# How the DRAM tensor handles reach the stages of the hybrid decode kernel: a dictionary replaces the attribute holder

A Trainium2 kernel in raw Bass, reviewed for correctness before it was run.

## The reference

~~~python
import jax, jax.numpy as jnp
from jax import lax
import numpy as np
D_MODEL = 1024
BATCH = 1
SEQ = 2048
DEPTH = 1
DEC_BATCH = 8
DEC_SEQ = 8
PAST_LEN = 4096
PAGE_SIZE = 128
D_CONV = D_MODEL // 2
CONV_WIDTH = 3
N_HEADS = 8
HEAD_DIM = 64
N_KV_HEADS = 2
GROUP = N_HEADS // N_KV_HEADS
D_ATT = N_HEADS * HEAD_DIM
D_KV = N_KV_HEADS * HEAD_DIM
N_IDX_HEADS = 8
IDX_DIM = 64
TOPK_MAX = 256
Q_BLOCK = 128
EPS = 1e-6
NEG = -1e30
IN_SIZES = (D_CONV, D_CONV, D_CONV, D_CONV, D_ATT, D_KV, D_KV, D_ATT,
            N_IDX_HEADS * IDX_DIM, IDX_DIM, N_IDX_HEADS, D_MODEL, D_MODEL)
D_IN = sum(IN_SIZES)
kernel_name = "hybrid_conv_dsa_gated_decode_step"
def rmsnorm(x, g):
    xf = x.astype(jnp.float32)
    y = xf * lax.rsqrt(jnp.mean(xf * xf, axis=-1, keepdims=True) + EPS)
    return (y * g.astype(jnp.float32)).astype(x.dtype)
def split_cols(h):
    idx, acc = [], 0
    for s in IN_SIZES[:-1]:
        acc += s
        idx.append(acc)
    return jnp.split(h, idx, axis=-1)
def alibi_slopes():
    h = jnp.arange(N_HEADS, dtype=jnp.float32) + 1.0
    return jnp.exp2(-8.0 * h / N_HEADS).reshape(N_KV_HEADS, GROUP)
def short_conv(u, prev, conv_w):
    T = u.shape[1]
    up = jnp.concatenate([prev.astype(u.dtype), u], axis=1)
    y = conv_w[0] * up[:, 0:T]
    for j in range(1, CONV_WIDTH):
        y = y + conv_w[j] * up[:, j:j + T]
    return y, up[:, T:]
def indexer_select(qi, wi, kidx, q_pos, k_sel):
    L = kidx.shape[1]
    s = jnp.einsum('bqhd,bsd->bqhs', qi, kidx)
    s = jnp.einsum('bqhs,bqh->bqs', jax.nn.relu(s), wi).astype(jnp.float32)
    k_pos = jnp.arange(L)
    s = jnp.where(k_pos[None, None, :] <= q_pos[None, :, None], s, -jnp.inf)
    _, sel = lax.top_k(s, k_sel)
    return sel
def sparse_attend(q, kg, vg, sel, q_pos):
    B, Tq = q.shape[0], q.shape[1]
    s = jnp.einsum('bqhgd,bqkhd->bqhgk', q, kg).astype(jnp.float32) * (HEAD_DIM ** -0.5)
    dist = (q_pos[None, :, None] - sel).astype(jnp.float32)
    s = s - alibi_slopes()[None, None, :, :, None] * dist[:, :, None, None, :]
    valid = (sel <= q_pos[None, :, None])[:, :, None, None, :]
    p = jax.nn.softmax(jnp.where(valid, s, NEG), axis=-1).astype(vg.dtype)
    o = jnp.einsum('bqhgk,bqkhd->bqhgd', p, vg)
    return o.reshape(B, Tq, D_ATT)
def gather_rows(a, ix):
    return jax.vmap(lambda aa, ii: aa[ii])(a, ix)
def prompt_attention(q, k, v, qi, wi, kidx):
    B, S = q.shape[0], q.shape[1]
    k_sel = min(TOPK_MAX, S // 4)
    qb = min(Q_BLOCK, S)
    nb = S // qb
    def block(i):
        start = i * qb
        q_b = lax.dynamic_slice_in_dim(q, start, qb, axis=1)
        qi_b = lax.dynamic_slice_in_dim(qi, start, qb, axis=1)
        wi_b = lax.dynamic_slice_in_dim(wi, start, qb, axis=1)
        q_pos = start + jnp.arange(qb)
        sel = indexer_select(qi_b, wi_b, kidx, q_pos, k_sel)
        return sparse_attend(q_b, gather_rows(k, sel), gather_rows(v, sel), sel, q_pos)
    out = lax.map(block, jnp.arange(nb))
    return out.transpose(1, 0, 2, 3).reshape(B, S, D_ATT)
def sample_attention(q, k_new, v_new, qi, wi, kidx_new, cache_k, cache_v, cache_kidx, page_table):
    DB, T = q.shape[0], q.shape[1]
    past = page_table.shape[1] * PAGE_SIZE
    L = past + T
    kidx_past = cache_kidx[page_table].reshape(DB, past, IDX_DIM)
    kidx_all = jnp.concatenate([kidx_past.astype(kidx_new.dtype), kidx_new], axis=1)
    q_pos = past + jnp.arange(T)
    sel = indexer_select(qi, wi, kidx_all, q_pos, min(TOPK_MAX, L // 4))
    in_past = (sel < past)[..., None, None]
    ps = jnp.minimum(sel, past - 1)
    phys = jax.vmap(lambda pt, ii: pt[ii])(page_table, ps // PAGE_SIZE)
    off = ps % PAGE_SIZE
    ns = jnp.clip(sel - past, 0, T - 1)
    kg = jnp.where(in_past, cache_k[phys, off].astype(k_new.dtype), gather_rows(k_new, ns))
    vg = jnp.where(in_past, cache_v[phys, off].astype(v_new.dtype), gather_rows(v_new, ns))
    return sparse_attend(q, kg, vg, sel, q_pos)
def layer(x, norm_gain, w_in, conv_w, w_up_conv, w_up_attn, w_out, conv_prev, attend):
    B, T = x.shape[0], x.shape[1]
    xn = rmsnorm(x, norm_gain)
    h = jnp.einsum('btd,dn->btn', xn, w_in)
    cb, cc, cu, cz, q, k, v, az, iq, ik, iw, gc, ga = split_cols(h)
    conv_y, conv_state = short_conv(cc * cu, conv_prev, conv_w)
    y_conv = cb * conv_y * jax.nn.silu(cz)
    q = q.reshape(B, T, N_KV_HEADS, GROUP, HEAD_DIM)
    k = k.reshape(B, T, N_KV_HEADS, HEAD_DIM)
    v = v.reshape(B, T, N_KV_HEADS, HEAD_DIM)
    iq = iq.reshape(B, T, N_IDX_HEADS, IDX_DIM) * (IDX_DIM ** -0.5)
    iw = iw * (N_IDX_HEADS ** -0.5)
    y_attn = attend(q, k, v, iq, iw, ik) * jax.nn.silu(az)
    m = (jax.nn.sigmoid(gc) * jnp.einsum('btc,cd->btd', y_conv, w_up_conv)
         + jax.nn.sigmoid(ga) * jnp.einsum('bta,ad->btd', y_attn, w_up_attn))
    x = x + jnp.einsum('btd,de->bte', m, w_out)
    return x, k, v, ik, conv_state
def setup_inputs(seed: int = 0) -> dict:
    key = jax.random.key(seed)
    ks = jax.random.split(key, 16)
    n_pages = PAST_LEN // PAGE_SIZE
    used = DEC_BATCH * n_pages
    n_phys = used + max(1, used // 4)
    f = jnp.float32
    x_prompt = jax.random.normal(ks[0], (BATCH, SEQ, D_MODEL), f)
    x_sample = jax.random.normal(ks[1], (DEC_BATCH, DEC_SEQ, D_MODEL), f)
    cache_k = jax.random.normal(ks[2], (DEPTH, n_phys, PAGE_SIZE, N_KV_HEADS, HEAD_DIM), f)
    cache_v = jax.random.normal(ks[3], (DEPTH, n_phys, PAGE_SIZE, N_KV_HEADS, HEAD_DIM), f)
    cache_kidx = jax.random.normal(ks[4], (DEPTH, n_phys, PAGE_SIZE, IDX_DIM), f)
    state_conv = jax.random.normal(ks[5], (DEPTH, DEC_BATCH, CONV_WIDTH - 1, D_CONV), f)
    page_table = jax.random.permutation(ks[6], n_phys)[:used].reshape(DEC_BATCH, n_pages).astype(jnp.int32)
    norm_gain = 1.0 + 0.1 * jax.random.normal(ks[7], (DEPTH, D_MODEL), f)
    w_in = jax.random.normal(ks[8], (DEPTH, D_MODEL, D_IN), f) * D_MODEL ** -0.5
    conv_w = jax.random.normal(ks[9], (DEPTH, CONV_WIDTH, D_CONV), f) * CONV_WIDTH ** -0.5
    w_up_conv = jax.random.normal(ks[10], (DEPTH, D_CONV, D_MODEL), f) * D_CONV ** -0.5
    w_up_attn = jax.random.normal(ks[11], (DEPTH, D_ATT, D_MODEL), f) * D_ATT ** -0.5
    w_out = jax.random.normal(ks[12], (DEPTH, D_MODEL, D_MODEL), f) * D_MODEL ** -0.5
    final_gain = 1.0 + 0.1 * jax.random.normal(ks[13], (D_MODEL,), f)
    return {"x_prompt": x_prompt, "x_sample": x_sample, "cache_k": cache_k, "cache_v": cache_v,
            "cache_kidx": cache_kidx, "state_conv": state_conv, "page_table": page_table,
            "norm_gain": norm_gain, "w_in": w_in, "conv_w": conv_w, "w_up_conv": w_up_conv,
            "w_up_attn": w_up_attn, "w_out": w_out, "final_gain": final_gain}
def reference(x_prompt, x_sample, cache_k, cache_v, cache_kidx, state_conv, page_table,
              norm_gain, w_in, conv_w, w_up_conv, w_up_attn, w_out, final_gain):
    xp, xs = x_prompt, x_sample
    kp_l, vp_l, ip_l, cp_l, ks_l, vs_l, is_l, cs_l = [], [], [], [], [], [], [], []
    for l in range(DEPTH):
        prev_p = jnp.zeros((xp.shape[0], CONV_WIDTH - 1, D_CONV), xp.dtype)
        xp, kp, vp, ip, cp = layer(xp, norm_gain[l], w_in[l], conv_w[l], w_up_conv[l], w_up_attn[l],
                                   w_out[l], prev_p, prompt_attention)
        ck, cv, ci = cache_k[l], cache_v[l], cache_kidx[l]
        attend_s = lambda q, k, v, qi, wi, ki, ck=ck, cv=cv, ci=ci: sample_attention(
            q, k, v, qi, wi, ki, ck, cv, ci, page_table)
        xs, ks_, vs_, is_, cs = layer(xs, norm_gain[l], w_in[l], conv_w[l], w_up_conv[l], w_up_attn[l],
                                      w_out[l], state_conv[l], attend_s)
        kp_l.append(kp); vp_l.append(vp); ip_l.append(ip); cp_l.append(cp)
        ks_l.append(ks_); vs_l.append(vs_); is_l.append(is_); cs_l.append(cs)
    y_prompt = rmsnorm(xp, final_gain)
    y_sample = rmsnorm(xs, final_gain)
    return (y_prompt, y_sample,
            jnp.stack(kp_l), jnp.stack(vp_l), jnp.stack(ip_l), jnp.stack(cp_l),
            jnp.stack(ks_l), jnp.stack(vs_l), jnp.stack(is_l), jnp.stack(cs_l))
_drawn_inputs = setup_inputs
def setup_inputs(seed=0):
    import zlib
    import numpy as np
    out = dict(_drawn_inputs(seed))
    spreads = {}
    factors = {}
    for name, (base, spread) in spreads.items():
        noise = np.random.default_rng([zlib.crc32(name.encode()), seed]).standard_normal(out[name].shape)
        drawn = base * np.exp(spread * noise) if base else spread * noise
        out[name] = __import__('jax').numpy.asarray(drawn.astype(out[name].dtype))
    for name, factor in factors.items():
        out[name] = (out[name] * factor).astype(out[name].dtype)
    return out
~~~

## The kernel before

This version passed the check below.

Parts that the change does not touch are left out, as marked.

~~~python
from contextlib import ExitStack, contextmanager
import concourse.bass as bass
from concourse import mybir
F32 = mybir.dt.float32
I32 = mybir.dt.int32
ALU = mybir.AluOpType
ACT = mybir.ActivationFunctionType
AX_X = mybir.AxisListType.X
D = 1024
S = 2048
DB, DT = 8, 8
ST = DB * DT
DC = 512
NH, HD, NKV = 8, 64, 2
G = NH // NKV
NI, ID = 8, 64
PAGE, NPAGE = 128, 32
PAST = PAGE * NPAGE
TOPK = 256
EPS = 1e-6
P = 128
KC = D // P
NT = S // P
BAND = 512
NBAND = S // BAND
TPB = BAND // P
BIG = 1.0e33
MASKED = -1.0e30
TAKEN = -3.0e38
SLOPES = [2.0 ** (-8.0 * (h + 1) / NH) for h in range(NH)]
ISCALE = float(NI) ** -0.5
QSCALE = float(HD) ** -0.5
O_B, O_C, O_U, O_Z, O_Q, O_K, O_V, O_AZ, O_IQ, O_IK, O_IW, O_GC, O_GA = (
    0, 512, 1024, 1536, 2048, 2560, 2688, 2816, 3328, 3840, 3904, 3912, 4936)
KVW = 2 * NKV * HD
IKW = ID + NI
class Named:
    def __init__(self, **things):
        self.__dict__.update(things)
class Chain:
    def __init__(self, eng, sem):
        self.eng, self.sem, self.n = eng, sem, 0
    def done(self, ins):
        ins.then_inc(self.sem, 1)
        self.n += 1
        self.eng.wait_ge(self.sem, self.n)
class Stage:
    def __init__(self, nc, ctx, name):
        self.nc, self.ctx, self.name, self.sems = nc, ctx, name, []
    def sb(self, name, shape, dt=F32):
        return self.ctx.enter_context(self.nc.sbuf_tensor(f"{self.name}_{name}", shape, dt))
    def psum(self, name, shape):
        return self.ctx.enter_context(self.nc.psum_tensor(f"{self.name}_{name}", shape, F32))
    def sem(self, name):
        self.sems.append(self.ctx.enter_context(self.nc.semaphore(f"{self.name}_{name}")))
        return self.sems[-1]
    @contextmanager
    def round(self):
# ... lines 59 to 88 left out
def stage_norm(nc, c, a):
    with ExitStack() as ctx:
        m = Stage(nc, ctx, "norm")
        gain = m.sb("gain", [P, D])
        wkv = m.sb("wkv", [P, KC, KVW])
        wik = m.sb("wik", [P, KC, IKW])
# ... lines 95 to 102 left out
        ps_kv = m.psum("ps_kv", [P, 512])
        ps_kt = m.psum("ps_kt", [P, 4, P])
        (weights, squared, meaned, rooted, normed, turned, staged, kept, projected, evacuated,
         k_turned, k_kept, own) = [m.sem(n) for n in (
            "weights", "squared", "meaned", "rooted", "normed", "turned", "staged", "kept",
            "projected", "evacuated", "k_turned", "k_kept", "own")]
        own_act = m.sem("own_act")
        x_ready = [m.sem(f"x_ready{s}") for s in range(2)]
        stored = [m.sem(f"stored{s}") for s in range(2)]
        x_tiles = a.x_prompt.rearrange("b (t p) d -> (b t) p d", p=P)
        win = a.w_in.rearrange("l (k p) n -> (l p) k n", p=P)
        k_out = a.new_k_prompt.rearrange("l b (t p) h d -> (l b t) p (h d)", p=P)
        v_out = a.new_v_prompt.rearrange("l b (t p) h d -> (l b t) p (h d)", p=P)
        i_out = a.new_kidx_prompt.rearrange("l b (t p) d -> (l b t) p d", p=P)
        with m.round() as block:
            @block.sync
            def _(sp):
                sp.dma_start(gain[:], a.norm_gain[0:1, :].to_broadcast([P, D])).then_inc(weights, 16)
                sp.dma_start(wkv[:], win[:, :, O_K:O_K + KVW]).then_inc(weights, 16)
                sp.dma_start(wik[:], win[:, :, O_IK:O_IK + IKW]).then_inc(weights, 16)
                sp.wait_ge(weights, 48)
        def tiles(n, rows, dram, dst):
            with m.round() as block:
                @block.sync
                def _(sp):
                    def load(t):
                        if t >= 2:
                            sp.wait_ge(normed, t - 1)
                        sp.dma_start(x_in[0:rows, t % 2, :], dram(t)[0]).then_inc(x_ready[t % 2], 16)
                    for t in range(min(n, 2)):
                        load(t)
                    for t in range(n):
                        s = t % 2
                        sp.wait_ge(evacuated, t + 1)
                        _, ko, vo, io = dram(t)
                        sp.dma_start(ko, kv[0:rows, s, 0:P]).then_inc(stored[s], 16)
                        sp.dma_start(vo, kv[0:rows, s, P:2 * P]).then_inc(stored[s], 16)
# ... lines 140 to 170 left out
                def _(dve):
                    v = Chain(dve, own)
                    def norm(t):
# ... lines 174 to 183 left out
                        nc.vector.scalar_tensor_tensor(xn[0:rows, s, :], x_in[0:rows, s, :], st[0:rows, s, 3:4],
                                                       gain[0:rows, :], ALU.mult, ALU.mult).then_inc(normed, 1)
                    def evacuate(t):
                        s = t % 2
# ... lines 188 to 233 left out
        with nc.Fori(0, NBAND) as i:
            def dram(t):
                u = i * TPB + t
                return x_tiles[u], k_out[u], v_out[u], i_out[u]
            def dst(t):
                u = i * TPB + t
                return (c.xnT[:, :, bass.ds(u * P, P)], c.kT[:, bass.ds(u * P, P)], c.ikT[:, bass.ds(u * P, P)],
                        c.v[:, bass.ds(u * P, P)], c.iw[:, bass.ds(u * NI, NI)])
            tiles(TPB, P, dram, dst)
        def sample_dram(t):
            return (a.x_sample.rearrange("b t d -> (b t) d"), a.new_k_sample.rearrange("l b t h d -> (l b t) (h d)"),
                    a.new_v_sample.rearrange("l b t h d -> (l b t) (h d)"),
                    a.new_kidx_sample.rearrange("l b t d -> (l b t) d"))
        tiles(1, ST, sample_dram, lambda t: (c.xsT[:], c.ksT[:], c.iksT[:], c.vs[:], c.iws[:]))
def stage_prompt_attention(nc, c, a):
    with ExitStack() as ctx:
        m = Stage(nc, ctx, "attn")
        wq = m.sb("wq", [P, 2, KC, NH * HD])
        qT = m.sb("qT", [P, 2, 4, BAND])
        q_idx = m.sb("q_idx", [P, 4, P])
        q_att = m.sb("q_att", [P, G, P])
        relu = m.sb("relu", [P, 4, 512])
# ... lines 256 to 260 left out
        later = m.sb("later", [P, BAND])
        att = m.sb("att", [P, NH * HD])
        attT = m.sb("attT", [P, 4, P])
        iw = m.sb("iw", [P, NI])
        first = m.sb("first", [P, 1])
# ... lines 266 to 270 left out
        ps_p = m.psum("ps_p", [P, 2, 4, P])
        ps_o = m.psum("ps_o", [P, NH * HD])
        ps_f = m.psum("ps_f", [P, 4, P])
        (loaded, projected, kept, q_staged, tile_ready, scored, rectified, summed, masked, scaled,
         multiplied, biased, maxed, exped, turned, turned_kept, weighted, normalised, att_turned,
         att_kept, stored, own) = [m.sem(n) for n in (
            "loaded", "projected", "kept", "q_staged", "tile_ready", "scored", "rectified", "summed",
            "masked", "scaled", "multiplied", "biased", "maxed", "exped", "turned", "turned_kept",
            "weighted", "normalised", "att_turned", "att_kept", "stored", "own")]
        win = a.w_in.rearrange("l (k p) n -> (l p) k n", p=P)
        attn_out = a.attn_t.rearrange("(n p) t -> p n t", p=P)
        with m.round() as block:
            @block.sync
            def _(sp):
                for j, col in enumerate((O_IQ, O_Q)):
                    sp.dma_start(wq[:, j], win[:, :, col:col + NH * HD]).then_inc(loaded, 16)
                sp.wait_ge(loaded, 32)
        def project(b):
            with m.round() as block:
                @block.tensor
# ... lines 291 to 305 left out
        def tile(b, i):
            nch = b + 1
            L = nch * BAND
            T = i + b * TPB
            with m.round() as block:
                @block.scalar
                def _(act):
# ... lines 313 to 346 left out
                    act.wait_ge(att_turned, 1)
                    nc.scalar.activation(attT[:], ps_f[:], ACT.Copy).then_inc(att_kept, 1)
                @block.vector
                def _(dve):
# ... lines 351 to 398 left out
                    nc.vector.tensor_tensor(att[:].rearrange("p (h d) -> p h d", d=HD),
                                            ps_o[:].rearrange("p (h d) -> p h d", d=HD),
                                            rowsum[:].unsqueeze(2).to_broadcast([P, NH, HD]), ALU.mult).then_inc(normalised, 1)
                @block.tensor
                def _(pe):
# ... lines 404 to 458 left out
                def _(sp):
                    sp.wait_ge(att_kept, 1)
                    sp.dma_start(attn_out[:, :, bass.ds(T * P, P)], attT[:]).then_inc(stored, 16)
                    sp.wait_ge(stored, 16)
        for b in range(NBAND):
# ... lines 464 to 466 left out
KEYS = PAST + ST
QT = 4
TPR = PAGE // QT
def stage_sample_attention(nc, c, a):
    with ExitStack() as ctx:
        m = Stage(nc, ctx, "samp")
        k = Named()
        k.rows = m.sb("rows", [P, DB], I32)
        k.table = m.sb("table", [P, DB], I32)
        k.ints = m.sb("ints", [P, 16], I32)
        k.step8 = m.sb("step8", [P, NH], F32)
        k.low = m.sb("low", [P, 2], F32)
        k.same_t = m.sb("same_t", [P, DT])
        k.same_b = m.sb("same_b", [P, DB])
        k.later = m.sb("later", [ST, ST])
        k.newpos = m.sb("newpos", [ST, ST])
        k.slopes = m.sb("slopes", [ST, NH, DT])
        k.sel = m.sb("sel", [P, DB, ST])
        k.spread = m.sb("spread", [ST, DB, NH * DT])
        k.iq_bd = m.sb("iq_bd", [P, DB, P])
        k.q_bd = m.sb("q_bd", [P, DB, NH * DT])
        k.iw_rows = m.sb("iw_rows", [P, DB])
        k.bias = m.sb("bias", [ST, KEYS])
        k.attT = m.sb("attT", [HD, NH, ST])
        sample_scores(nc, c, a, k)
        sample_attend(nc, c, a, k)
def sample_scores(nc, c, a, o):
    (rows, table, ints, step8, low, same_t, same_b, later, newpos, slopes) = (
        o.rows, o.table, o.ints, o.step8, o.low, o.same_t, o.same_b, o.later, o.newpos, o.slopes)
    sel, spread, iq_bd, q_bd, iw_rows, bias = o.sel, o.spread, o.iq_bd, o.q_bd, o.iw_rows, o.bias
    with ExitStack() as ctx:
        m = Stage(nc, ctx, "sidx")
        kidx = m.sb("kidx", [P, DB, TPR * ID])
        with ExitStack() as inner:
            w = Stage(nc, inner, "sprj")
            wq = w.sb("wq", [P, 2, KC, NH * HD])
            qs = w.sb("qs", [P, 2, 4, ST])
            ps = w.psum("ps", [P, 8, ST])
            (tabled, loaded, stored, spread_in, ready, rowed, gathered, projected, kept, own) = [w.sem(n) for n in (
                "tabled", "loaded", "stored", "spread_in", "ready", "rowed", "gathered", "projected", "kept", "own")]
            win = a.w_in.rearrange("l (k p) n -> (l p) k n", p=P)
            with w.round() as block:
                @block.sync
                def _(sp):
                    for q in range(QT):
                        sp.dma_start(table[q::QT, :], a.page_table.rearrange("b j -> j b"),
                                     allow_slow_non_contiguous=True).then_inc(tabled, 16)
                    for b in range(DB):
                        sp.dma_start(a.iw_scratch[b].rearrange("h t -> t h"), c.iws[b * DT:(b + 1) * DT, :],
                                     allow_slow_non_contiguous=True).then_inc(stored, 16)
                    for j, col in enumerate((O_IQ, O_Q)):
                        sp.dma_start(wq[:, j], win[:, :, col:col + NH * HD]).then_inc(loaded, 16)
                    sp.wait_ge(stored, 16 * DB)
                    for half in range(2):
                        sp.dma_start(iw_rows[half * 64:half * 64 + 64, :], a.iw_scratch.rearrange("b h t -> (h t) b"),
                                     allow_slow_non_contiguous=True).then_inc(spread_in, 16)
                    sp.wait_ge(spread_in, 32)
                @block.gpsimd
                def _(pool):
                    nc.gpsimd.iota(ints[:, 0:1], [[0, 1]], base=0, channel_multiplier=1).then_inc(ready, 1)
                    nc.gpsimd.iota(ints[:, 8:16], [[1, 8]], base=0, channel_multiplier=0).then_inc(ready, 1)
                    nc.gpsimd.memset(iq_bd[:], 0.0).then_inc(ready, 1)
                    nc.gpsimd.memset(q_bd[:], 0.0).then_inc(ready, 1)
                    nc.gpsimd.memset(sel[:], 0.0).then_inc(ready, 1)
                    nc.gpsimd.memset(later[:], 0.0).then_inc(ready, 1)
                    pool.wait_ge(ready, 6)
                    nc.gpsimd.affine_select(out=later[:], in_=later[:], compare_op=ALU.is_ge, fill=MASKED, base=0,
                                            pattern=[[-1, ST]], channel_multiplier=1).then_inc(ready, 1)
                    pool.wait_ge(ready, 7)
                    v = later[:].rearrange("p (b t) -> p b t", t=DT)
                    nc.gpsimd.affine_select(out=v, in_=v, compare_op=ALU.is_ge, fill=MASKED, base=DT - 1,
                                            pattern=[[DT, DB], [0, DT]], channel_multiplier=-1).then_inc(ready, 1)
                    pool.wait_ge(rowed, 1)
                    src = a.cache_kidx.rearrange("l n (q t) d -> (l n q) (t d)", q=QT)
                    for b in range(DB):
                        pool.indirect_dma_start(kidx[:, b, :], None, src,
                                                bass.IndirectOffsetOnAxis(ap=rows[:, b:b + 1], axis=0)).then_inc(gathered, 16)
                    pool.wait_ge(gathered, 16 * DB)
                    pool.dma_reset()
                @block.tensor
                def _(pe):
                    pe.wait_ge(loaded, 32)
                    for g in range(8):
# ... lines 550 to 559 left out
                def _(dve):
# ... lines 561 to 563 left out
                    v.done(nc.vector.tensor_scalar(ints[:, 1:2], ints[:, 0:1], 3, None, ALU.bitwise_and))
                    dve.wait_ge(tabled, 16 * QT)
                    v.done(nc.vector.tensor_scalar(rows[:], table[:], float(QT), None, ALU.mult))
                    nc.vector.tensor_tensor(rows[:], rows[:], ints[:, 1:2].to_broadcast([P, DB]), ALU.add).then_inc(rowed, 1)
                    v.done(nc.vector.tensor_scalar(ints[:, 2:3], ints[:, 0:1], 7, None, ALU.bitwise_and))
                    v.done(nc.vector.tensor_scalar(ints[:, 3:4], ints[:, 0:1], 3, None, ALU.logical_shift_right))
# ... lines 570 to 573 left out
                    for b in range(DB):
                        v.done(nc.vector.tensor_copy(sel[:, b, b * DT:(b + 1) * DT], same_t[:]))
                    for h in range(NH):
                        v.done(nc.vector.tensor_scalar(slopes[:, h, :], same_t[0:ST, :], SLOPES[h], None, ALU.mult))
# ... lines 578 to 607 left out
        with m.round() as block:
# ... lines 609 to 663 left out
            def _(dve):
                v = Chain(dve, own)
                def rectify(g):
# ... lines 667 to 671 left out
                    nc.vector.tensor_scalar(relu[0:n, g % 2, 0:width], ps_i[0:n, g % 2, 0:width], 0.0,
                                            iw_rows[0:n, b:b + 1], ALU.max, ALU.mult).then_inc(rectified, 1)
                def collect(ch):
                    dve.wait_ge(summed, (ch + 1) * DB)
# ... lines 676 to 700 left out
def sample_attend(nc, c, a, o):
    rows, spread, q_bd, bias, attT = o.rows, o.spread, o.q_bd, o.bias, o.attT
    with ExitStack() as ctx:
        m = Stage(nc, ctx, "satt")
        R = NH * DT
# ... lines 706 to 712 left out
        probT = m.sb("probT", [P, 2, 8, R])
        att = m.sb("att", [R, 2, HD])
        chunk_max = m.sb("chunk_max", [R, 2, 16])
        negmax = m.sb("negmax", [R, 2])
# ... lines 717 to 720 left out
        ps_o = m.psum("ps_o", [R, P])
        ps_f = m.psum("ps_f", [HD, R])
        (indexed, staged, turned, kept, multiplied, moved, maxed, exped, p_turned, p_kept, weighted,
         normalised, att_turned, att_kept, stored, own) = [m.sem(n) for n in (
            "indexed", "staged", "turned", "kept", "multiplied", "moved", "maxed", "exped", "p_turned", "p_kept",
            "weighted", "normalised", "att_turned", "att_kept", "stored", "own")]
        k_in = [m.sem(f"k_in{u}") for u in range(2)]
        v_in = [m.sem(f"v_in{u}") for u in range(2)]
        NC = PAST // 512
        k_src = a.cache_k.rearrange("l n (q t) h d -> (l n q) (t h d)", q=QT)
        v_src = a.cache_v.rearrange("l n (q t) h d -> (l n q) (t h d)", q=QT)
        def pair(i):
            with m.round() as block:
                @block.gpsimd
                def _(pool):
                    pool.wait_ge(indexed, 1)
                    for dst, src, sems in ((keys, k_src, k_in), (values, v_src, v_in)):
                        for u in range(2):
                            pool.indirect_dma_start(dst[:, u].rearrange("p v d -> p (v d)"), None, src,
                                                    bass.IndirectOffsetOnAxis(ap=row_ids[:, u:u + 1], axis=0)
                                                    ).then_inc(sems[u], 16)
# ... lines 742 to 816 left out
                def _(act):
# ... lines 818 to 833 left out
                    for u in range(2):
# ... lines 835 to 844 left out
                        act.wait_ge(att_turned, u + 1)
                        dst = attT[:].rearrange("d h (b t) -> d h b t", t=DT)[:, :, bass.ds(i * 2 + u, 1), :]
                        nc.scalar.activation(dst, ps_f[:].rearrange("d (h t) -> d h t", t=DT).unsqueeze(2),
                                             ACT.Copy).then_inc(att_kept, 1)
                    act.wait_ge(att_kept, 2)
                @block.vector
                def _(dve):
# ... lines 852 to 865 left out
                    for u in range(2):
# ... lines 867 to 869 left out
                        for kv in range(NKV):
                            r = slice(kv * 32, kv * 32 + 32)
                            last = nc.vector.tensor_scalar(att[r, u, :], ps_o[r, kv * HD:(kv + 1) * HD],
                                                           rowsum[r, u:u + 1], None, ALU.mult)
                        last.then_inc(normalised, 1)
        with nc.Fori(0, DB // 2) as i:
            pair(i)
        with m.round() as block:
            @block.sync
            def _(sp):
                sp.dma_start(a.attn_t.rearrange("(h d) t -> d h t", d=HD)[:, :, S:S + ST], attT[:]).then_inc(stored, 16)
                sp.wait_ge(stored, 16)
def stage_gates(nc, c, a):
    with ExitStack() as ctx:
        m = Stage(nc, ctx, "gate")
        w = m.sb("w", [P, 2, 4, KC, P])
        wg = m.sb("wg", [P, 2, KC, 4 * P])
        convw = m.sb("convw", [P, 3, 4])
        p_all = m.sb("p_all", [P, 2 + S])
        p_new = m.sb("p_new", [P, DB, 2 + DT])
        u_sb = m.sb("u_sb", [P, 2, 512])
        z_sb = m.sb("z_sb", [P, 2, 512])
        y_sb = m.sb("y_sb", [P, 2, 512])
        out_sb = m.sb("out_sb", [P, 4, 512])
        ps = m.psum("ps", [P, 8, 512])
        (prev, projected, u_kept, z_kept, multiplied, gated, acted, saved, own) = [m.sem(n) for n in (
            "prev", "projected", "u_kept", "z_kept", "multiplied", "gated", "acted", "saved", "own")]
        loaded = [m.sem(f"loaded{s}") for s in range(2)]
        stored = [m.sem(f"stored{s}") for s in range(4)]
        win = a.w_in.rearrange("l (k p) n -> (l p) k n", p=P)
        conv_out = a.conv_t.rearrange("(g p) t -> g p t", p=P)
        state = a.state_conv.rearrange("l b j (g p) -> g p (l b) j", p=P)
        new_p = a.new_conv_prompt.rearrange("l b j (g p) -> g p (l b j)", p=P)
        new_s = a.new_conv_sample.rearrange("l b j (g p) -> g p (l b) j", p=P)
        chunks = [(ch * 512, 512) for ch in range(NBAND)] + [(S, ST)]
        def tokens(k, ch):
            return c.xnT[:, k, ch * 512:(ch + 1) * 512] if ch < NBAND else c.xsT[:, k, :]
        with m.round() as block:
            @block.sync
            def _(sp):
                for j in range(3):
                    sp.dma_start(convw[:, j, :], a.conv_w[0, j, :].rearrange("(g p) -> p g", p=P),
                                 allow_slow_non_contiguous=True).then_inc(prev, 16)
                sp.wait_ge(prev, 48)
            @block.vector
            def _(dve):
                nc.vector.memset(p_all[:, 0:2], 0.0)
        def conv(g):
            with m.round() as block:
                @block.sync
                def _(sp):
                    for j, col in enumerate((O_C, O_U, O_Z, O_B)):
                        sp.dma_start(w[:, 0, j], win[:, :, bass.ds(g * P + col, P)]).then_inc(loaded[0], 16)
                    for b in range(DB):
                        sp.dma_start(p_new[:, b, 0:2], state[g][:, b, :], allow_slow_non_contiguous=True).then_inc(prev, 16)
                    for ch, (t0, width) in enumerate(chunks):
                        sp.wait_ge(gated, ch + 1)
                        sp.dma_start(conv_out[g][:, t0:t0 + width], y_sb[:, ch % 2, 0:width]).then_inc(stored[ch % 2], 16)
                    sp.dma_start(new_p[g], p_all[:, S:S + 2], allow_slow_non_contiguous=True).then_inc(stored[2], 16)
                    for b in range(DB):
                        sp.dma_start(new_s[g][:, b, :], p_new[:, b, DT:DT + 2],
                                     allow_slow_non_contiguous=True).then_inc(stored[2], 16)
                    sp.wait_ge(stored[0], 48)
# ... lines 933 to 987 left out
        def plain(n_groups, func, col, out):
            with m.round() as block:
                items = [(gr, n, ch) for gr in range(n_groups) for n in range(4) for ch in range(len(chunks))]
                @block.sync
                def _(sp):
                    for gr in range(n_groups):
                        sp.dma_start(wg[:, gr], win[:, :, bass.ds(col(gr), 4 * P)]).then_inc(loaded[gr], 16)
                    for j, (gr, n, ch) in enumerate(items):
                        t0, width = chunks[ch]
# ... lines 997 to 1012 left out
                def _(act):
                    for j, (gr, n, ch) in enumerate(items):
                        width = chunks[ch][1]
                        act.wait_ge(projected, j + 1)
                        if j >= 4:
                            act.wait_ge(stored[j % 4], 16 * (j // 4))
                        nc.scalar.activation(out_sb[:, j % 4, 0:width], ps[:, j % 8, 0:width], func).then_inc(acted, 1)
        with nc.Fori(0, DC // P) as g:
            conv(g)
        silu_out = a.silu_t.rearrange("(n p) t -> n p t", p=P)
        gates_out = a.gates_t.rearrange("(n p) t -> n p t", p=P)
        plain(1, ACT.Silu, lambda gr: O_AZ, lambda gr, n: silu_out[n])
        with nc.Fori(0, 2) as i:
            plain(2, ACT.Sigmoid, lambda gr: (i * 2 + gr) * 512 + O_GC, lambda gr, n: gates_out[(i * 2 + gr) * 4 + n])
def stage_merge(nc, a):
    with ExitStack() as ctx:
        m = Stage(nc, ctx, "merge")
        up_c = m.sb("up_c", [P, 4, D])
        up_a = m.sb("up_a", [P, 4, D])
        w_out = m.sb("w_out", [P, KC, D])
        gain = m.sb("gain", [P, D])
        conv = m.sb("conv", [P, 4, BAND])
        silu = m.sb("silu", [P, 4, BAND])
        attn = m.sb("attn", [P, 4, BAND])
        gates = m.sb("gates", [P, 16, BAND])
        merged = m.sb("merged", [P, KC, BAND])
        part = m.sb("part", [P, BAND])
        x = m.sb("x", [P, TPB, D])
        y = m.sb("y", [P, 2, D])
        junk = m.sb("junk", [P, D])
        st = m.sb("st", [P, 2, 8])
        ps_u = m.psum("ps_u", [P, 4, 512])
        ps_y = m.psum("ps_y", [P, 2, D])
        (weights, conv_in, attn_in, x_in, gated, upped, merged_n, out_done, added, squared, meaned,
         rooted, finished, own, own_act) = [m.sem(n) for n in (
            "weights", "conv_in", "attn_in", "x_in", "gated", "upped", "merged_n", "out_done", "added",
            "squared", "meaned", "rooted", "finished", "own", "own_act")]
        gates_in = [m.sem(f"gates_in{s}") for s in range(4)]
        stored = [m.sem(f"stored{s}") for s in range(2)]
        with m.round() as block:
            @block.sync
            def _(sp):
                sp.dma_start(up_c[:], a.w_up_conv.rearrange("l (k p) n -> (l p) k n", p=P)).then_inc(weights, 16)
                sp.dma_start(up_a[:], a.w_up_attn.rearrange("l (k p) n -> (l p) k n", p=P)).then_inc(weights, 16)
                sp.dma_start(w_out[:], a.w_out.rearrange("l (k p) n -> (l p) k n", p=P)).then_inc(weights, 16)
                sp.dma_start(gain[:], a.final_gain.rearrange("(a d) -> a d", a=1).to_broadcast([P, D])).then_inc(weights, 16)
                sp.wait_ge(weights, 64)
        def band(cols, width, x_src, y_dst):
            rows = min(width, P)
            nt = width // rows
            with m.round() as block:
                @block.sync
                def _(sp):
                    def rows_of(t):
                        return t.rearrange("(n p) t -> p n t", p=P)
                    sp.dma_start(conv[:, :, 0:width], rows_of(a.conv_t)[:, :, cols]).then_inc(conv_in, 16)
                    sp.dma_start(silu[:, :, 0:width], rows_of(a.silu_t)[:, :, cols]).then_inc(attn_in, 16)
                    sp.dma_start(attn[:, :, 0:width], rows_of(a.attn_t)[:, :, cols]).then_inc(attn_in, 16)
                    for q in range(4):
                        for half in range(2):
                            n = half * KC + 2 * q
                            sp.dma_start(gates[:, n:n + 2, 0:width],
                                         rows_of(a.gates_t)[:, n:n + 2, cols]).then_inc(gates_in[q], 16)
                    sp.dma_start(x[0:rows, 0:nt, :], x_src).then_inc(x_in, 16)
                    for t in range(nt):
                        sp.wait_ge(finished, t + 1)
                        sp.dma_start(y_dst(t), y[0:rows, t % 2, :]).then_inc(stored[t % 2], 16)
                    for s in range(min(nt, 2)):
                        sp.wait_ge(stored[s], 16 * ((nt + 1 - s) // 2))
                @block.tensor
                def _(pe):
                    pe.wait_ge(conv_in, 16)
                    for n in range(KC):
                        if n >= 2:
                            pe.wait_ge(merged_n, n - 1)
                        for k in range(4):
                            nc.tensor.matmul(ps_u[:, 2 * (n % 2), 0:width], up_c[:, k, n * P:(n + 1) * P],
                                             conv[:, k, 0:width], start=(k == 0), stop=(k == 3))
                        if n == 0:
                            pe.wait_ge(gated, 1)
                        for k in range(4):
                            last = nc.tensor.matmul(ps_u[:, 2 * (n % 2) + 1, 0:width], up_a[:, k, n * P:(n + 1) * P],
                                                    attn[:, k, 0:width], start=(k == 0), stop=(k == 3))
                        last.then_inc(upped, 1)
                    pe.wait_ge(merged_n, KC)
                    for t in range(nt):
                        if t >= 2:
                            pe.wait_ge(added, t - 1)
                        for half in range(2):
                            for k in range(KC):
                                last = nc.tensor.matmul(ps_y[0:rows, t % 2, half * 512:(half + 1) * 512],
                                                        merged[:, k, t * rows:(t + 1) * rows],
                                                        w_out[:, k, half * 512:(half + 1) * 512],
                                                        start=(k == 0), stop=(k == KC - 1))
                        last.then_inc(out_done, 1)
                @block.vector
                def _(dve):
                    v = Chain(dve, own)
                    dve.wait_ge(attn_in, 32)
                    nc.vector.tensor_tensor(attn[:, :, 0:width], attn[:, :, 0:width], silu[:, :, 0:width],
                                            ALU.mult).then_inc(gated, 1)
                    for n in range(KC):
                        dve.wait_ge(upped, n + 1)
                        dve.wait_ge(gates_in[n // 2], 32)
                        v.done(nc.vector.tensor_tensor(merged[:, n, 0:width], ps_u[:, 2 * (n % 2), 0:width],
                                                       gates[:, n, 0:width], ALU.mult))
# ... lines 1119 to 1130 left out
                    def finish(t):
# ... lines 1132 to 1139 left out
                        nc.vector.scalar_tensor_tensor(y[0:rows, s, :], y[0:rows, s, :], st[0:rows, s, 3:4],
                                                       gain[0:rows, :], ALU.mult, ALU.mult).then_inc(finished, 1)
                    for t in range(nt):
                        add(t)
# ... lines 1144 to 1147 left out
                    for t in range(nt):
                        s = t % 2
                        act.wait_ge(added, t + 1)
                        o.done(nc.scalar.activation(junk[0:rows, :], y[0:rows, s, :], ACT.Square,
                                                    accum_out=st[0:rows, s, 0:1]))
                        nc.scalar.activation(st[0:rows, s, 5:6], st[0:rows, s, 0:1], ACT.Copy).then_inc(squared, 1)
                        act.wait_ge(meaned, t + 1)
                        nc.scalar.activation(st[0:rows, s, 2:3], st[0:rows, s, 1:2], ACT.Sqrt).then_inc(rooted, 1)
        with nc.Fori(0, NBAND) as i:
            xb = a.x_prompt.rearrange("b (i t p) d -> (b i) p t d", p=P, t=TPB)[i]
            yb = a.y_prompt.rearrange("b (t p) d -> (b t) p d", p=P)
            band(bass.ds(i * BAND, BAND), BAND, xb, lambda t: yb[i * TPB + t])
        band(slice(S, S + ST), ST, a.x_sample.rearrange("b t d -> (b t) d").unsqueeze(1),
             lambda t: a.y_sample.rearrange("b t d -> (b t) d"))
def hybrid_kernel(nc, a):
    with ExitStack() as ctx:
        def sb(name, shape):
            return ctx.enter_context(nc.sbuf_tensor(name, shape, F32))
        c = Named()
        c.ident = sb("ident", [P, P])
        c.xnT = sb("xnT", [P, KC, S])
        c.xsT = sb("xsT", [P, KC, ST])
        c.ksT = sb("ksT", [P, ST])
        c.iksT = sb("iksT", [P, ST])
        c.vs = sb("vs", [ST, P])
        c.iws = sb("iws", [ST, NI])
        with ExitStack() as prompt:
            def of_prompt(name, shape):
                return prompt.enter_context(nc.sbuf_tensor(name, shape, F32))
# ... lines 1177 to 1188 left out
INPUTS = ["x_prompt", "x_sample", "cache_k", "cache_v", "cache_kidx", "state_conv", "page_table",
          "norm_gain", "w_in", "conv_w", "w_up_conv", "w_up_attn", "w_out", "final_gain"]
OUTPUTS = {
    "y_prompt": (1, S, D), "y_sample": (DB, DT, D),
    "new_k_prompt": (1, 1, S, NKV, HD), "new_v_prompt": (1, 1, S, NKV, HD),
    "new_kidx_prompt": (1, 1, S, ID), "new_conv_prompt": (1, 1, 2, DC),
    "new_k_sample": (1, DB, DT, NKV, HD), "new_v_sample": (1, DB, DT, NKV, HD),
    "new_kidx_sample": (1, DB, DT, ID), "new_conv_sample": (1, DB, 2, DC),
}
def kernel(**inputs):
# ... lines 1199 to 1201 left out
    nc = bacc.Bacc("TRN2", target_bir_lowering=False, num_devices=1)
    dram, arrays = {}, {}
    for name in INPUTS:
        x = np.ascontiguousarray(inputs[name])
        arrays[f"in_{name}"] = x
        dram[name] = nc.dram_tensor(f"in_{name}", x.shape, mybir.dt.from_np(x.dtype), kind="ExternalInput").ap()
    for name, shape in OUTPUTS.items():
        dram[name] = nc.dram_tensor(f"out_{name}", shape, F32, kind="ExternalOutput").ap()
    for name, rows in (("attn_t", DC), ("conv_t", DC), ("silu_t", DC), ("gates_t", 2 * D)):
        dram[name] = nc.dram_tensor(name, (rows, S + ST), F32).ap()
    dram["iw_scratch"] = nc.dram_tensor("iw_scratch", (DB, NI, DT), F32).ap()
    hybrid_kernel(nc, Named(**dram))
    r = run_bass_kernel_spmd(nc, [arrays], core_ids=[0])
    return tuple(r.results[0][f"out_{name}"] for name in OUTPUTS)
~~~

## The change

The change simplifies how DRAM access patterns are passed around. `kernel` already builds a dictionary `dram` from names to access patterns, so it now hands that dictionary to `hybrid_kernel`, and the stages that use DRAM tensors look them up by key. `Named` becomes a plain attribute bag for the SBUF tensors that stages attach one by one. The instructions, buffers and semaphores are meant to stay as they were.

~~~diff
--- before.py
+++ after.py
@@ -34,10 +34,9 @@
     0, 512, 1024, 1536, 2048, 2560, 2688, 2816, 3328, 3840, 3904, 3912, 4936)
 KVW = 2 * NKV * HD
 IKW = ID + NI
 class Named:
-    def __init__(self, **things):
-        self.__dict__.update(things)
+    pass
 class Chain:
     def __init__(self, eng, sem):
         self.eng, self.sem, self.n = eng, sem, 0
     def done(self, ins):
@@ -108,17 +107,17 @@
             "projected", "evacuated", "k_turned", "k_kept", "own")]
         own_act = m.sem("own_act")
         x_ready = [m.sem(f"x_ready{s}") for s in range(2)]
         stored = [m.sem(f"stored{s}") for s in range(2)]
-        x_tiles = a.x_prompt.rearrange("b (t p) d -> (b t) p d", p=P)
-        win = a.w_in.rearrange("l (k p) n -> (l p) k n", p=P)
-        k_out = a.new_k_prompt.rearrange("l b (t p) h d -> (l b t) p (h d)", p=P)
-        v_out = a.new_v_prompt.rearrange("l b (t p) h d -> (l b t) p (h d)", p=P)
-        i_out = a.new_kidx_prompt.rearrange("l b (t p) d -> (l b t) p d", p=P)
+        x_tiles = a["x_prompt"].rearrange("b (t p) d -> (b t) p d", p=P)
+        win = a["w_in"].rearrange("l (k p) n -> (l p) k n", p=P)
+        k_out = a["new_k_prompt"].rearrange("l b (t p) h d -> (l b t) p (h d)", p=P)
+        v_out = a["new_v_prompt"].rearrange("l b (t p) h d -> (l b t) p (h d)", p=P)
+        i_out = a["new_kidx_prompt"].rearrange("l b (t p) d -> (l b t) p d", p=P)
         with m.round() as block:
             @block.sync
             def _(sp):
-                sp.dma_start(gain[:], a.norm_gain[0:1, :].to_broadcast([P, D])).then_inc(weights, 16)
+                sp.dma_start(gain[:], a["norm_gain"][0:1, :].to_broadcast([P, D])).then_inc(weights, 16)
                 sp.dma_start(wkv[:], win[:, :, O_K:O_K + KVW]).then_inc(weights, 16)
                 sp.dma_start(wik[:], win[:, :, O_IK:O_IK + IKW]).then_inc(weights, 16)
                 sp.wait_ge(weights, 48)
         def tiles(n, rows, dram, dst):
@@ -240,11 +239,11 @@
                 return (c.xnT[:, :, bass.ds(u * P, P)], c.kT[:, bass.ds(u * P, P)], c.ikT[:, bass.ds(u * P, P)],
                         c.v[:, bass.ds(u * P, P)], c.iw[:, bass.ds(u * NI, NI)])
             tiles(TPB, P, dram, dst)
         def sample_dram(t):
-            return (a.x_sample.rearrange("b t d -> (b t) d"), a.new_k_sample.rearrange("l b t h d -> (l b t) (h d)"),
-                    a.new_v_sample.rearrange("l b t h d -> (l b t) (h d)"),
-                    a.new_kidx_sample.rearrange("l b t d -> (l b t) d"))
+            return (a["x_sample"].rearrange("b t d -> (b t) d"), a["new_k_sample"].rearrange("l b t h d -> (l b t) (h d)"),
+                    a["new_v_sample"].rearrange("l b t h d -> (l b t) (h d)"),
+                    a["new_kidx_sample"].rearrange("l b t d -> (l b t) d"))
         tiles(1, ST, sample_dram, lambda t: (c.xsT[:], c.ksT[:], c.iksT[:], c.vs[:], c.iws[:]))
 def stage_prompt_attention(nc, c, a):
     with ExitStack() as ctx:
         m = Stage(nc, ctx, "attn")
@@ -276,10 +275,10 @@
          att_kept, stored, own) = [m.sem(n) for n in (
             "loaded", "projected", "kept", "q_staged", "tile_ready", "scored", "rectified", "summed",
             "masked", "scaled", "multiplied", "biased", "maxed", "exped", "turned", "turned_kept",
             "weighted", "normalised", "att_turned", "att_kept", "stored", "own")]
-        win = a.w_in.rearrange("l (k p) n -> (l p) k n", p=P)
-        attn_out = a.attn_t.rearrange("(n p) t -> p n t", p=P)
+        win = a["w_in"].rearrange("l (k p) n -> (l p) k n", p=P)
+        attn_out = a["attn_t"].rearrange("(n p) t -> p n t", p=P)
         with m.round() as block:
             @block.sync
             def _(sp):
                 for j, col in enumerate((O_IQ, O_Q)):
@@ -503,23 +502,23 @@
             qs = w.sb("qs", [P, 2, 4, ST])
             ps = w.psum("ps", [P, 8, ST])
             (tabled, loaded, stored, spread_in, ready, rowed, gathered, projected, kept, own) = [w.sem(n) for n in (
                 "tabled", "loaded", "stored", "spread_in", "ready", "rowed", "gathered", "projected", "kept", "own")]
-            win = a.w_in.rearrange("l (k p) n -> (l p) k n", p=P)
+            win = a["w_in"].rearrange("l (k p) n -> (l p) k n", p=P)
             with w.round() as block:
                 @block.sync
                 def _(sp):
                     for q in range(QT):
-                        sp.dma_start(table[q::QT, :], a.page_table.rearrange("b j -> j b"),
+                        sp.dma_start(table[q::QT, :], a["page_table"].rearrange("b j -> j b"),
                                      allow_slow_non_contiguous=True).then_inc(tabled, 16)
                     for b in range(DB):
-                        sp.dma_start(a.iw_scratch[b].rearrange("h t -> t h"), c.iws[b * DT:(b + 1) * DT, :],
+                        sp.dma_start(a["iw_scratch"][b].rearrange("h t -> t h"), c.iws[b * DT:(b + 1) * DT, :],
                                      allow_slow_non_contiguous=True).then_inc(stored, 16)
                     for j, col in enumerate((O_IQ, O_Q)):
                         sp.dma_start(wq[:, j], win[:, :, col:col + NH * HD]).then_inc(loaded, 16)
                     sp.wait_ge(stored, 16 * DB)
                     for half in range(2):
-                        sp.dma_start(iw_rows[half * 64:half * 64 + 64, :], a.iw_scratch.rearrange("b h t -> (h t) b"),
+                        sp.dma_start(iw_rows[half * 64:half * 64 + 64, :], a["iw_scratch"].rearrange("b h t -> (h t) b"),
                                      allow_slow_non_contiguous=True).then_inc(spread_in, 16)
                     sp.wait_ge(spread_in, 32)
                 @block.gpsimd
                 def _(pool):
@@ -536,9 +535,9 @@
                     v = later[:].rearrange("p (b t) -> p b t", t=DT)
                     nc.gpsimd.affine_select(out=v, in_=v, compare_op=ALU.is_ge, fill=MASKED, base=DT - 1,
                                             pattern=[[DT, DB], [0, DT]], channel_multiplier=-1).then_inc(ready, 1)
                     pool.wait_ge(rowed, 1)
-                    src = a.cache_kidx.rearrange("l n (q t) d -> (l n q) (t d)", q=QT)
+                    src = a["cache_kidx"].rearrange("l n (q t) d -> (l n q) (t d)", q=QT)
                     for b in range(DB):
                         pool.indirect_dma_start(kidx[:, b, :], None, src,
                                                 bass.IndirectOffsetOnAxis(ap=rows[:, b:b + 1], axis=0)).then_inc(gathered, 16)
                     pool.wait_ge(gathered, 16 * DB)
@@ -726,10 +725,10 @@
             "weighted", "normalised", "att_turned", "att_kept", "stored", "own")]
         k_in = [m.sem(f"k_in{u}") for u in range(2)]
         v_in = [m.sem(f"v_in{u}") for u in range(2)]
         NC = PAST // 512
-        k_src = a.cache_k.rearrange("l n (q t) h d -> (l n q) (t h d)", q=QT)
-        v_src = a.cache_v.rearrange("l n (q t) h d -> (l n q) (t h d)", q=QT)
+        k_src = a["cache_k"].rearrange("l n (q t) h d -> (l n q) (t h d)", q=QT)
+        v_src = a["cache_v"].rearrange("l n (q t) h d -> (l n q) (t h d)", q=QT)
         def pair(i):
             with m.round() as block:
                 @block.gpsimd
                 def _(pool):
@@ -876,9 +875,9 @@
             pair(i)
         with m.round() as block:
             @block.sync
             def _(sp):
-                sp.dma_start(a.attn_t.rearrange("(h d) t -> d h t", d=HD)[:, :, S:S + ST], attT[:]).then_inc(stored, 16)
+                sp.dma_start(a["attn_t"].rearrange("(h d) t -> d h t", d=HD)[:, :, S:S + ST], attT[:]).then_inc(stored, 16)
                 sp.wait_ge(stored, 16)
 def stage_gates(nc, c, a):
     with ExitStack() as ctx:
         m = Stage(nc, ctx, "gate")
@@ -895,21 +894,21 @@
         (prev, projected, u_kept, z_kept, multiplied, gated, acted, saved, own) = [m.sem(n) for n in (
             "prev", "projected", "u_kept", "z_kept", "multiplied", "gated", "acted", "saved", "own")]
         loaded = [m.sem(f"loaded{s}") for s in range(2)]
         stored = [m.sem(f"stored{s}") for s in range(4)]
-        win = a.w_in.rearrange("l (k p) n -> (l p) k n", p=P)
-        conv_out = a.conv_t.rearrange("(g p) t -> g p t", p=P)
-        state = a.state_conv.rearrange("l b j (g p) -> g p (l b) j", p=P)
-        new_p = a.new_conv_prompt.rearrange("l b j (g p) -> g p (l b j)", p=P)
-        new_s = a.new_conv_sample.rearrange("l b j (g p) -> g p (l b) j", p=P)
+        win = a["w_in"].rearrange("l (k p) n -> (l p) k n", p=P)
+        conv_out = a["conv_t"].rearrange("(g p) t -> g p t", p=P)
+        state = a["state_conv"].rearrange("l b j (g p) -> g p (l b) j", p=P)
+        new_p = a["new_conv_prompt"].rearrange("l b j (g p) -> g p (l b j)", p=P)
+        new_s = a["new_conv_sample"].rearrange("l b j (g p) -> g p (l b) j", p=P)
         chunks = [(ch * 512, 512) for ch in range(NBAND)] + [(S, ST)]
         def tokens(k, ch):
             return c.xnT[:, k, ch * 512:(ch + 1) * 512] if ch < NBAND else c.xsT[:, k, :]
         with m.round() as block:
             @block.sync
             def _(sp):
                 for j in range(3):
-                    sp.dma_start(convw[:, j, :], a.conv_w[0, j, :].rearrange("(g p) -> p g", p=P),
+                    sp.dma_start(convw[:, j, :], a["conv_w"][0, j, :].rearrange("(g p) -> p g", p=P),
                                  allow_slow_non_contiguous=True).then_inc(prev, 16)
                 sp.wait_ge(prev, 48)
             @block.vector
             def _(dve):
@@ -1018,10 +1017,10 @@
                             act.wait_ge(stored[j % 4], 16 * (j // 4))
                         nc.scalar.activation(out_sb[:, j % 4, 0:width], ps[:, j % 8, 0:width], func).then_inc(acted, 1)
         with nc.Fori(0, DC // P) as g:
             conv(g)
-        silu_out = a.silu_t.rearrange("(n p) t -> n p t", p=P)
-        gates_out = a.gates_t.rearrange("(n p) t -> n p t", p=P)
+        silu_out = a["silu_t"].rearrange("(n p) t -> n p t", p=P)
+        gates_out = a["gates_t"].rearrange("(n p) t -> n p t", p=P)
         plain(1, ACT.Silu, lambda gr: O_AZ, lambda gr, n: silu_out[n])
         with nc.Fori(0, 2) as i:
             plain(2, ACT.Sigmoid, lambda gr: (i * 2 + gr) * 512 + O_GC, lambda gr, n: gates_out[(i * 2 + gr) * 4 + n])
 def stage_merge(nc, a):
@@ -1051,12 +1050,12 @@
         stored = [m.sem(f"stored{s}") for s in range(2)]
         with m.round() as block:
             @block.sync
             def _(sp):
-                sp.dma_start(up_c[:], a.w_up_conv.rearrange("l (k p) n -> (l p) k n", p=P)).then_inc(weights, 16)
-                sp.dma_start(up_a[:], a.w_up_attn.rearrange("l (k p) n -> (l p) k n", p=P)).then_inc(weights, 16)
-                sp.dma_start(w_out[:], a.w_out.rearrange("l (k p) n -> (l p) k n", p=P)).then_inc(weights, 16)
-                sp.dma_start(gain[:], a.final_gain.rearrange("(a d) -> a d", a=1).to_broadcast([P, D])).then_inc(weights, 16)
+                sp.dma_start(up_c[:], a["w_up_conv"].rearrange("l (k p) n -> (l p) k n", p=P)).then_inc(weights, 16)
+                sp.dma_start(up_a[:], a["w_up_attn"].rearrange("l (k p) n -> (l p) k n", p=P)).then_inc(weights, 16)
+                sp.dma_start(w_out[:], a["w_out"].rearrange("l (k p) n -> (l p) k n", p=P)).then_inc(weights, 16)
+                sp.dma_start(gain[:], a["final_gain"].rearrange("(a d) -> a d", a=1).to_broadcast([P, D])).then_inc(weights, 16)
                 sp.wait_ge(weights, 64)
         def band(cols, width, x_src, y_dst):
             rows = min(width, P)
             nt = width // rows
@@ -1064,16 +1063,16 @@
                 @block.sync
                 def _(sp):
                     def rows_of(t):
                         return t.rearrange("(n p) t -> p n t", p=P)
-                    sp.dma_start(conv[:, :, 0:width], rows_of(a.conv_t)[:, :, cols]).then_inc(conv_in, 16)
-                    sp.dma_start(silu[:, :, 0:width], rows_of(a.silu_t)[:, :, cols]).then_inc(attn_in, 16)
-                    sp.dma_start(attn[:, :, 0:width], rows_of(a.attn_t)[:, :, cols]).then_inc(attn_in, 16)
+                    sp.dma_start(conv[:, :, 0:width], rows_of(a["conv_t"])[:, :, cols]).then_inc(conv_in, 16)
+                    sp.dma_start(silu[:, :, 0:width], rows_of(a["silu_t"])[:, :, cols]).then_inc(attn_in, 16)
+                    sp.dma_start(attn[:, :, 0:width], rows_of(a["attn_t"])[:, :, cols]).then_inc(attn_in, 16)
                     for q in range(4):
                         for half in range(2):
                             n = half * KC + 2 * q
                             sp.dma_start(gates[:, n:n + 2, 0:width],
-                                         rows_of(a.gates_t)[:, n:n + 2, cols]).then_inc(gates_in[q], 16)
+                                         rows_of(a["gates_t"])[:, n:n + 2, cols]).then_inc(gates_in[q], 16)
                     sp.dma_start(x[0:rows, 0:nt, :], x_src).then_inc(x_in, 16)
                     for t in range(nt):
                         sp.wait_ge(finished, t + 1)
                         sp.dma_start(y_dst(t), y[0:rows, t % 2, :]).then_inc(stored[t % 2], 16)
@@ -1153,13 +1152,13 @@
                         nc.scalar.activation(st[0:rows, s, 5:6], st[0:rows, s, 0:1], ACT.Copy).then_inc(squared, 1)
                         act.wait_ge(meaned, t + 1)
                         nc.scalar.activation(st[0:rows, s, 2:3], st[0:rows, s, 1:2], ACT.Sqrt).then_inc(rooted, 1)
         with nc.Fori(0, NBAND) as i:
-            xb = a.x_prompt.rearrange("b (i t p) d -> (b i) p t d", p=P, t=TPB)[i]
-            yb = a.y_prompt.rearrange("b (t p) d -> (b t) p d", p=P)
+            xb = a["x_prompt"].rearrange("b (i t p) d -> (b i) p t d", p=P, t=TPB)[i]
+            yb = a["y_prompt"].rearrange("b (t p) d -> (b t) p d", p=P)
             band(bass.ds(i * BAND, BAND), BAND, xb, lambda t: yb[i * TPB + t])
-        band(slice(S, S + ST), ST, a.x_sample.rearrange("b t d -> (b t) d").unsqueeze(1),
-             lambda t: a.y_sample.rearrange("b t d -> (b t) d"))
+        band(slice(S, S + ST), ST, a["x_sample"].rearrange("b t d -> (b t) d").unsqueeze(1),
+             lambda t: a["y_sample"].rearrange("b t d -> (b t) d"))
 def hybrid_kernel(nc, a):
     with ExitStack() as ctx:
         def sb(name, shape):
             return ctx.enter_context(nc.sbuf_tensor(name, shape, F32))
@@ -1209,7 +1208,7 @@
         dram[name] = nc.dram_tensor(f"out_{name}", shape, F32, kind="ExternalOutput").ap()
     for name, rows in (("attn_t", DC), ("conv_t", DC), ("silu_t", DC), ("gates_t", 2 * D)):
         dram[name] = nc.dram_tensor(name, (rows, S + ST), F32).ap()
     dram["iw_scratch"] = nc.dram_tensor("iw_scratch", (DB, NI, DT), F32).ap()
-    hybrid_kernel(nc, Named(**dram))
+    hybrid_kernel(nc, dram)
     r = run_bass_kernel_spmd(nc, [arrays], core_ids=[0])
     return tuple(r.results[0][f"out_{name}"] for name in OUTPUTS)
~~~

## The check

The check is the build for the chip, then a run in the instruction-level simulator with its race detector on. The run must end, and the outputs must be finite and agree with the reference within bounds. The ways it can end:

A. it passes
B. a data race: two accesses to the same memory (SBUF, PSUM or DRAM) that nothing orders, a PSUM bank conflict among them
C. a semaphore race: a wait that different increments can meet, or an increment or clear that is not ordered with a wait and can change what the wait sees
D. deadlock or hang: instructions wait on each other for ever, whether the build finds the cycle, the simulator stops, or the run times out
E. NaN or inf turns up in an output or on the way
F. wrong values: finite, but they differ from the reference by more than the check allows
G. a read of memory that was never written or still holds another tile's data, or an access out of bounds
H. the build refuses the kernel: no space, an operand or instruction that the hardware rules do not allow, or a check of the builder such as low-precision accumulation
I. the chip stops the program with an error

## The review, before the run

The edit acts at trace time only. It can matter in two ways: the Python fails before a kernel exists, or a lookup returns a different access pattern and so changes an instruction.

**Constructor of `Named`.** Its body is now `pass`, so any call with keyword arguments would raise. The visible calls are `c = Named()` in `hybrid_kernel`, `k = Named()` in `stage_sample_attention`, and the old `Named(**dram)`. The first two take no arguments and then assign attributes, which a plain class allows. The third became `hybrid_kernel(nc, dram)`.

**Attribute access left behind.** A surviving `a.x_prompt` on a dictionary would raise AttributeError during the build.
- `stage_norm`: `x_prompt`, `w_in`, `norm_gain`, `x_sample` and the six new k, v and kidx outputs are all converted.
- `stage_prompt_attention`: `w_in` and `attn_t` are converted.
- `sample_scores`: `w_in`, `page_table`, both uses of `iw_scratch`, and `cache_kidx` are converted.
- `sample_attend`: `cache_k`, `cache_v` and `attn_t` are converted.
- `stage_gates`: `w_in`, `conv_t`, `state_conv`, both new conv outputs, `conv_w`, `silu_t` and `gates_t` are converted.
- `stage_merge`: four weights, four scratch tensors, `x_prompt`, `y_prompt`, `x_sample` and `y_sample` are converted.

`c.` and `o.` still use attributes, correctly, because those objects stay `Named`.

**Keys.** The dictionary holds 14 `INPUTS`, 10 `OUTPUTS` and 5 scratch tensors, 29 in all. It is keyed by bare name; only the DRAM tensors themselves carry the `in_` or `out_` prefix. Every subscript in the diff matches a key, and all 29 are used in visible code. A stage needing a DRAM tensor only in an omitted line is therefore unlikely.

**Shadowing.** `stage_norm` defines a local `dram(t)`, but the dictionary arrives there as `a`, so they do not collide. The `a` in `"(a d) -> a d", a=1` is a rearrange axis and a keyword. The last lambda in `stage_merge` closes over `a`, which no visible line rebinds.

**Index and slice order.** `a["iw_scratch"][b].rearrange("h t -> t h")`, `a["conv_w"][0, j, :]`, `rows_of(a["gates_t"])[:, n:n + 2, cols]` and the `[i]` after the `x_prompt` rearrange apply the same operations in the same order. Shapes, strides and offsets are unchanged.

**Semaphores in the edited blocks.** No `then_inc` or `wait_ge` is altered.
- Norm `weights`: three DMAs give 48 against `wait_ge(weights, 48)`.
- `tabled`: four DMAs give 64 against `16 * QT`.
- Scratch `stored`: eight DMAs give 128 against `16 * DB`, and this wait precedes the read back into `iw_rows`.
- `spread_in`: two DMAs give 32 against 32. `gathered`: eight give 128 against 128.
- Merge `weights`: four give 64 against 64. `attn_in`: two give 32. Each `gates_in[q]`: two give 32.
- Gates `stored[0]`: chunks 0, 2 and 4 give 48 against 48.

**Buffers, PSUM and races.** No allocation, pool, bank, matmul flag or engine choice changes. The DRAM round trips through `attn_t`, `conv_t`, `silu_t`, `gates_t` and `iw_scratch` keep the waits of the version that passed. Trace order is unchanged, and the dictionary is only looked up, never iterated, by the stages.

**Numerics, NaN and uninitialised reads.** The arithmetic and write order are unchanged, so no new exposure appears.

**Least trusted place.** The omitted stretches deserve the least trust, mainly the end of `hybrid_kernel` and the unseen parts of `conv` and `plain`. A leftover `a.` there would stop the build. However, the visible setup of `stage_gates` and `sample_attend` derives most of their DRAM views (`win`, `conv_out`, `state`, `k_src`) before the engine blocks, and the blocks of `conv`, `plain` and `pair` use the views. `conv` and `plain` reach DRAM through `win`, `conv_out`, `new_p`, `new_s` and `out`, so a leftover is improbable.

The traced instruction stream should match that of the version that passed.

Chances: A 96%, B 0.5%, C 0.5%, D 0.5%, E 0.2%, F 0.5%, G 0.3%, H 1.3%, I 0.2%.

Forecast: A.

## The result

The version passed the check.

## Why

The change edits how Python finds the DRAM access patterns while the kernel is traced. It adds no instruction and alters no `then_inc`, `wait_ge`, tile shape or matmul flag in the lines shown. The version before passed the same check, so the question is whether the lookups give the same access patterns and the trace still completes.

**Names present.** `dram` is filled by `dram[name] = ...` for 14 inputs, 10 outputs and `attn_t`, `conv_t`, `silu_t`, `gates_t`, then by `dram["iw_scratch"]`, which makes 29 keys. Each subscript in the diff is one of these. The key is the bare name, while only the tensor carries `in_` or `out_`. A subscript such as `a["out_y_prompt"]` would have raised KeyError and stopped the build.

**Right name, not merely a valid one.** Several tensors share a shape: `cache_k` and `cache_v`, `w_up_conv` and `w_up_attn`, `conv_t`, `silu_t` and `attn_t`, `x_prompt` and the output `y_prompt`. Swapping two read sources of equal shape would build cleanly and can give wrong values. In every changed pair of lines that looks up a DRAM tensor, the old attribute and the new key are the same word, for example `k_src = a.cache_k.rearrange(...)` and `k_src = a["cache_k"].rearrange(...)`.

**No attribute use left on the dictionary.** A surviving `a.w_in` would raise AttributeError as soon as a stage traced it. All visible uses are converted. For the omitted lines, the pass shows that none lay on a path the build ran.

**Constructor.** `Named` now has the body `pass`. The visible remaining calls, `c = Named()` and `k = Named()`, take no arguments and set attributes afterwards. A leftover `Named(**dram)` would have raised TypeError; it became `hybrid_kernel(nc, dram)`.

**Order of views.** `a["iw_scratch"][b].rearrange("h t -> t h")` and `a["conv_w"][0, j, :]` apply the subscript by key first and then the same indexing as before. Shapes, strides and offsets are therefore the same.

**DRAM round trip in an edited block.** The weights go out to `iw_scratch` and come back into `iw_rows`. `sp.wait_ge(stored, 16 * DB)` separates the eight stores, 8 × 16 = 128, from the two loads. Its text did not change. Dropping it would have let the loads read bytes not yet written.

**Counts in the other edited blocks.** Norm `weights` gets 3 × 16 = 48 and waits for 48. Merge `weights` gets 64 and waits for 64. `tabled` gets 4 × 16 = 64 against `16 * QT`.

What the evidence does not settle: the instruction streams of the two versions were not compared, so that they are equal is reasoned from the diff. The ordering inside the omitted engine blocks rests on the two passes, not on lines that can be read here.

## On a chip

Whether the outputs stay within bounds on a chip is not run, and the edit does not touch that question.

## The review in hindsight

The forecast was right. The deciding step was to treat the edit as acting "at trace time only" and then list, stage by stage, each converted name against the 29 keys. In the lines shown, that closes both build failures, the leftover attribute and the missing key. The checks of `Named()` without arguments and of the local `dram(t)` in `stage_norm` deal with two further Python risks in those lines.

One step is thinner than its wording. "Every subscript in the diff matches a key" shows that a lookup succeeds, not that it finds the same tensor as before. With `cache_k` and `cache_v`, or `w_up_conv` and `w_up_attn`, equal in shape, a swap would pass that test and fail only in the values. The review names a lookup that "returns a different access pattern" as a way to fail, but never says that the old and new names were compared pair by pair. The diff shows they agree.

The list of views used by `conv` also leaves out `state`, which `conv` reads through `state[g][:, b, :]`. It is converted, and the review lists it earlier.

## What to carry to other kernels

When a change only replaces how tensors are looked up, compare each old name with its new key, and take most care where two tensors share a shape, because a swap there builds without complaint. Check every constructor call and every attribute use of the replaced object on the paths the build traces. If the views, indices, waits and increments then read the same, a pass of the earlier version is strong evidence for the ordering and the numbers, within what that check covers; comparing the two instruction streams, or running the check again, is what confirms it.
